# A change to a kernel

A Trainium2 kernel in Tile for eight cores. Each change is traced through the code before it is run; then its result is given, and at the end why.

## The inputs

From the reference program:

~~~python
D_MODEL = 1024
BATCH = 1
SEQ = 2048
DEPTH = 1
CHUNK = 64
Q_BLOCK = 128
MIX_WIDTH = D_MODEL
DIFF_WIDTH = MIX_WIDTH // 2
HGRN_WIDTH = MIX_WIDTH - DIFF_WIDTH
DIFF_HEAD_DIM = 64
DIFF_HEADS = DIFF_WIDTH // (2 * DIFF_HEAD_DIM)
HGRN_EXPAND = 128
HGRN_HEADS = HGRN_WIDTH // HGRN_EXPAND
HGRN_DK = HGRN_EXPAND
HGRN_DV = HGRN_WIDTH // HGRN_HEADS
D_FF = ((8 * D_MODEL + 3 * 256 - 1) // (3 * 256)) * 256
NORM_EPS = 1e-6
IN_WIDTHS = (
    2 * DIFF_HEADS * DIFF_HEAD_DIM,
    2 * DIFF_HEADS * DIFF_HEAD_DIM,
    DIFF_HEADS * 2 * DIFF_HEAD_DIM,
    HGRN_HEADS * HGRN_DK,
    HGRN_HEADS * HGRN_DK,
    HGRN_HEADS * HGRN_DV,
    HGRN_HEADS * HGRN_DV,
)
D_IN = sum(IN_WIDTHS)
SPLIT_POINTS = tuple(int(v) for v in np.cumsum(IN_WIDTHS)[:-1])
kernel_name = "hymba_diffattn_hgrn2_trunk"
_drawn_inputs = setup_float32
def setup_float32(seed: int = 0) -> dict:
    key = jax.random.key(0)
    ks = jax.random.split(key, 17)
    def normal(k, shape, scale):
        return jax.random.normal(k, shape, jnp.float32) * scale
    return {
        "x": normal(ks[0], (BATCH, SEQ, D_MODEL), 1.0),
        "attn_norm_g": 1.0 + normal(ks[1], (DEPTH, D_MODEL), 0.02),
        "w_in": normal(ks[2], (DEPTH, D_MODEL, D_IN), D_MODEL ** -0.5),
        "q_norm_g": 1.0 + normal(ks[3], (DEPTH, DIFF_HEAD_DIM), 0.02),
        "k_norm_g": 1.0 + normal(ks[4], (DEPTH, DIFF_HEAD_DIM), 0.02),
        "lambda_q1": normal(ks[5], (DEPTH, DIFF_HEAD_DIM), 0.1),
        "lambda_k1": normal(ks[6], (DEPTH, DIFF_HEAD_DIM), 0.1),
        "lambda_q2": normal(ks[7], (DEPTH, DIFF_HEAD_DIM), 0.1),
        "lambda_k2": normal(ks[8], (DEPTH, DIFF_HEAD_DIM), 0.1),
        "subln_g": 1.0 + normal(ks[9], (DEPTH, 2 * DIFF_HEAD_DIM), 0.02),
        "lower_bounds": normal(ks[10], (DEPTH, HGRN_HEADS * HGRN_DK), 0.1),
        "hgrn_norm_g": 1.0 + normal(ks[11], (DEPTH, HGRN_DV), 0.02),
        "w_out": normal(ks[12], (DEPTH, MIX_WIDTH, D_MODEL), MIX_WIDTH ** -0.5),
        "ffn_norm_g": 1.0 + normal(ks[13], (DEPTH, D_MODEL), 0.02),
        "w_gate": normal(ks[14], (DEPTH, D_MODEL, D_FF), D_MODEL ** -0.5),
        "w_up": normal(ks[15], (DEPTH, D_MODEL, D_FF), D_MODEL ** -0.5),
        "w_down": normal(ks[16], (DEPTH, D_FF, D_MODEL), D_FF ** -0.5),
    }
def setup_float32(seed=0):
    import zlib
    import numpy as np
    out = dict(_drawn_inputs(seed))
    spreads = {}
    factors = {'q_norm_g': 4.432,
     'k_norm_g': 5.52,
     'lambda_q1': 8.0,
     'lambda_k2': 2.952,
     'subln_g': 4.934,
     'hgrn_norm_g': 6.869,
     'ffn_norm_g': 4.325}
    for name, (base, spread) in spreads.items():
        noise = np.random.default_rng([zlib.crc32(name.encode()), seed]).standard_normal(out[name].shape)
        drawn = base * np.exp(spread * noise) if base else spread * noise
        out[name] = __import__('jax').numpy.asarray(drawn.astype(out[name].dtype))
    for name, factor in factors.items():
        out[name] = (out[name] * factor).astype(out[name].dtype)
    return out
def setup_inputs():
    return {k: jnp.asarray(v).astype(jnp.bfloat16) for k, v in setup_float32(0).items()}
~~~

## The kernel

This version passes the check below.

~~~python
import math
import numpy as np
import ml_dtypes
from concourse import mybir
import concourse.bass as bass
AF = mybir.ActivationFunctionType
ALU = mybir.AluOpType
AX = mybir.AxisListType
BF = mybir.dt.bfloat16
F16 = mybir.dt.float16
F32 = mybir.dt.float32
U16 = mybir.dt.uint16
EPS = 1e-6
BIG = 30000.0
GROUPS = [list(range(8))]
def input_shard_spec():
    return {"x": (None, ("core_a", "core_b", "hbm"), None)}
def _tables():
    s = np.arange(128)[:, None]
    t = np.arange(128)[None, :]
    def level(m):
        return (s // (2 * m) == t // (2 * m)) & (s % (2 * m) < m) & (t % (2 * m) >= m)
    lv = [level(64), level(32), level(16), level(8), (s // 8 == t // 8) & (s <= t)]
    m0 = lv[0].astype(ml_dtypes.bfloat16)
    mk = np.stack(lv[1:], 1).astype(np.uint16)
    ident = np.eye(128)
    blk = (s // 64 == t // 64).astype(np.float64)
    ka = np.zeros((8, 3, 2048), np.float16)
    qa = np.zeros((3, 1024), np.float16)
    b = (np.arange(2048) // 64) % 4
    a = (np.arange(1024) // 64) % 2
    for core in range(8):
        p = core % 2
        ka[core, 0] = 1.0
        for aa in range(2):
            ka[core, 1 + aa] = (b > 2 * p + aa)
    for aa in range(2):
        qa[1 + aa] = np.where(a == aa, -BIG, 0.0)
    wt = np.zeros((8, 72), np.float32)
    for core in range(8):
        for j in range(8):
            for i in range(8):
                wt[core, j * 8 + i] = 1.0 if j < i < core else 0.0
            wt[core, 64 + j] = 0.0 if j < core else 1.0e4
    u = np.uint16
    pk = np.concatenate([blk.astype(ml_dtypes.bfloat16).view(u), ident.astype(ml_dtypes.bfloat16).view(u),
                         (-ident).astype(np.float16).view(u), m0.view(u), mk.reshape(128, 512)], 1)
    ka = np.repeat(ka[:, :, None], 2, 2)
    qa = np.repeat(qa[:, None], 2, 1)
    return dict(idh=ident.astype(np.float16), pk=np.ascontiguousarray(pk), ka=ka, qa=qa, wt=wt)
def kernel(tc, ins, outs):
    nc = tc.nc
    out = outs[0]
    T = {k: nc.inline_tensor(v, name="tab_" + k) for k, v in _tables().items()}
    W_WO, W_WG, W_R1, W_T, W_R3, W_M = 0, 16384, 61440, 106496, 118784, 163840
    A_X, A_HT = W_M, W_M + 4096
    A_KA, A_QA, A_VA = W_M + 8192, W_M + 16384, W_M + 20480
    A_Z = W_M + 24640 + 32
    A_Z = (A_Z + 31) // 32 * 32
    A_MIX = A_HT
    with (
        tc.tile_pool(name="const", bufs=1) as cp,
        tc.tile_pool(name="small", bufs=4) as sp,
        tc.tile_pool(name="map", bufs=1) as mp,
        tc.tile_pool(name="ps", bufs=3, space=bass.MemoryType.PSUM) as pp,
        tc.tile_pool(name="ps2", bufs=5, space=bass.MemoryType.PSUM) as pp2,
    ):
        def mm(shape, dt=F32):
            return pp.tile(shape, dt, name="mm", tag="mm")
        def st(shape, dt=F32):
            return pp2.tile(shape, dt, name="st", tag="st")
        def dup(ap, n):
            return ap.unsqueeze(0).to_broadcast([n] + list(ap.shape))
        def dep(inst, on):
            tc.add_manual_dep(inst.ins, on.ins.name, mybir.DependencyInfo(mybir.DependencyClass.Sync, mybir.DependencyReason.DATA),
                              reason="queue order")
        def at(shape, dt, off, name):
            return mp.tile(shape, dt, name=name, offset=off)
        xt = at([128, 2, 1024], BF, A_X, "xt")
        xd = ins["x"][0].rearrange("(t p) d -> p t d", p=128)
        nc.sync.dma_start(out=xt[:, 0], in_=xd[:, 0])
        nc.sync.dma_start(out=xt[:, 1], in_=xd[:, 1])
        nc.scalar.preload_act_table_set("natural_log_exp_and_others")
        def cload(name, shape, dt, src, eng=None):
            t = cp.tile(shape, dt, name=name)
            (eng or nc.gpsimd).dma_start(out=t[:], in_=src)
            return t
        idh = cload("idh", [128, 128], F16, T["idh"][:], nc.scalar)
        ag = cload("ag", [128, 8], BF, ins["attn_norm_g"][0].rearrange("(k p) -> p k", p=128), nc.scalar)
        wid = ins["w_in"][0].rearrange("(k p) e -> p k e", p=128)
        NQ, NK, NV, NQR, NF, NI, NG = range(7)
        slot = {}
        order = [NK, NQ, NV, NF, NI, NQR, NG]
        for i, n in enumerate(order):
            w = at([128, 8, 512], BF, W_R1 + i * 8192, f"win{n}")
            nc.sync.dma_start(out=w[:, 0:4], in_=wid[:, 0:4, n * 512:(n + 1) * 512])
            nc.sync.dma_start(out=w[:, 4:8], in_=wid[:, 4:8, n * 512:(n + 1) * 512])
            slot[n] = w
        pk = cload("pk", [128, 1024], U16, T["pk"][:], nc.scalar)
        blk, idb, nidh, m0 = (pk[:, i * 128:(i + 1) * 128].bitcast(d) for i, d in enumerate([BF, BF, F16, BF]))
        mk = pk[:, 512:1024].rearrange("p (l n) -> p l n", l=4)
        qg = cp.tile([128, 1], BF, name="qg")
        kg = cp.tile([128, 1], BF, name="kg")
        for g, n in ((kg, "k_norm_g"), (qg, "q_norm_g")):
            for j in range(2):
                nc.gpsimd.dma_start(out=g[j * 64:j * 64 + 64, :], in_=ins[n][0].rearrange("(p o) -> p o", o=1))
        lamv = cp.tile([128, 4, 64], BF, name="lamv")
        for i, n in enumerate(["lambda_q1", "lambda_q2", "lambda_k1", "lambda_k2"]):
            nc.gpsimd.dma_start(out=lamv[:, i], in_=ins[n][0:1, :].to_broadcast([128, 64]))
        sg = cload("sg", [128, 1], BF, ins["subln_g"][0].rearrange("(p o) -> p o", o=1))
        hg = cload("hg", [128, 1], BF, ins["hgrn_norm_g"][0].rearrange("(p o) -> p o", o=1))
        fg = cload("fg", [128, 8], BF, ins["ffn_norm_g"][0].rearrange("(k p) -> p k", p=128))
        pid = nc.gpsimd.partition_id()
        wt = cp.tile([128, 72], F32, name="wt")
        nc.gpsimd.dma_start(out=wt[:], in_=T["wt"][bass.ds(pid, 1), :].to_broadcast([128, 72]))
        sil = []
        KA = at([67, 2, 2048], F16, A_KA, "KA")
        QA = at([67, 2, 1024], F16, A_QA, "QA")
        VA = at([128, 16, 130], BF, A_VA, "VA")
        nc.gpsimd.dma_start(out=KA[64:67], in_=T["ka"][bass.ds(pid, 1)].rearrange("o r j n -> (o r) j n"))
        nc.gpsimd.dma_start(out=QA[64:67], in_=T["qa"][:])
        eps64 = cp.tile([128, 1], F32, name="eps64")
        nc.vector.memset(eps64[:], 64 * EPS)
        eps = cp.tile([128, 1], F32, name="eps")
        nc.vector.memset(eps[:], EPS)
        onesb = cp.tile([128, 128], BF, name="onesb")
        nc.vector.memset(onesb[:], 1.0)
        zb = cp.tile([128, 512], BF, name="zb")
        nc.vector.memset(zb[:], 0.0)
        wp = st([128, 512])
        for _ in range(12):
            nc.tensor.matmul(wp[:], onesb[:], zb[:], start=True, stop=True)
        scm = cp.tile([128, 4, 256], BF, name="scm")
        nc.gpsimd.memset(scm[:], 1.0)
        nc.gpsimd.memset(scm[:, :, 0:1], 0.0)
        hT = at([128, 8, 256], F16, A_HT, "hT")
        for t in range(2):
            junk = at([128, 1024], BF, W_R3 + t * 2048, f"junk{t}")
            xn = at([128, 1024], F16, W_R3 + 4096 + t * 2048, f"xn{t}")
            ss = sp.tile([128, 1], F32, name="ss")
            nc.scalar.activation(junk[:], xt[:, t], AF.Square, accum_out=ss[:])
            ln = sp.tile([128, 1], F32, name="ln")
            nc.scalar.activation(ln[:], ss[:], AF.Ln, scale=1.0 / 1024, bias=eps[:])
            rs = sp.tile([128, 1], F32, name="rs")
            nc.scalar.activation(rs[:], ln[:], AF.Exp, scale=-0.5)
            nc.vector.tensor_scalar(xn[:], xt[:, t], rs[:], None, op0=ALU.mult)
            pt = mm([128, 8, 128], F16)
            for k in range(8):
                nc.tensor.transpose(pt[:, k], xn[:, k * 128:(k + 1) * 128], idh[:])
            hev = nc.vector.tensor_mul(hT[:, :, t * 128:(t + 1) * 128], pt[:],
                                       ag[:].unsqueeze(2).to_broadcast([128, 8, 128]))
        kgf = cp.tile([128, 1], F32, name="kgf")
        qgf = cp.tile([128, 1], F32, name="qgf")
        with tc.issue_after(hev.ins):
            nc.vector.tensor_copy(kgf[:], kg[:])
            nc.vector.tensor_copy(qgf[:], qg[:])
        def projT(n, half):
            ps = st([128, 2, 256])
            for m in range(2):
                c = (half * 2 + m) * 128
                for k in range(8):
                    nc.tensor.matmul(ps[:, m], slot[n][:, k, c:c + 128], hT[:, k], start=(k == 0), stop=(k == 7))
            return ps
        def projN(n, t):
            ps = st([128, 512])
            for k in range(8):
                nc.tensor.matmul(ps[:], hT[:, k, t * 128:(t + 1) * 128], slot[n][:, k], start=(k == 0), stop=(k == 7))
            return ps
        ksrc = at([128, 8, 256], F16, A_Z, "ksrc")
        qsrc = at([128, 8, 128], F16, A_Z + 4096, "qsrc")
        vsrc = at([128, 8, 2, 130], BF, A_Z + 6144, "vsrc")
        nc.gpsimd.memset(vsrc[:, :, :, 128:130], 1.0)
        def qknorm(n, half, gvec):
            ps = projT(n, half)
            o = W_R3 + 8192 + ((half + (0 if n == NK else 2)) % 2) * 6144
            sq = at([128, 2, 256], BF, o, f"sq{n}{half}")
            nc.scalar.activation(sq[:], ps[:], AF.Square)
            p2 = mm([128, 512])
            nc.tensor.matmul(p2[:], blk, sq[:].rearrange("p a b -> p (a b)"), start=True, stop=True)
            rt = at([128, 2, 256], F32, o + 2048, f"rt{n}{half}")
            rtf = rt[:].rearrange("p a b -> p (a b)")
            if n == NK:
                nc.scalar.activation(rtf, p2[:], AF.Ln, scale=1.0 / 64, bias=eps[:])
            else:
                nc.scalar.activation(rtf, p2[:], AF.Ln, bias=eps64[:])
            nc.scalar.activation(rtf, rtf, AF.Exp, scale=-0.5)
            return ps, rt
        for half in range(2):
            ps, rt = qknorm(NK, half, kgf)
            kv = ksrc[:].rearrange("p (h r) n -> p h r n", r=2)
            hs = slice(half * 2, half * 2 + 2)
            nc.vector.scalar_tensor_tensor(kv[:, hs, 0], ps[:], kgf[:], rt[:], op0=ALU.mult, op1=ALU.mult)
            nc.vector.tensor_copy(kv[:, hs, 1], kv[:, hs, 0])
        with tc.collective(replica_groups=GROUPS, shared_outs=[KA[0:64]], sems=1) as cc:
            incs = 0
            for j in range(2):
                incs += cc.remote_dma_broadcast_einops(KA[0:64, j].rearrange("p (r n) -> p r n", r=8), ksrc[j * 64:j * 64 + 64],
                                                       remote_sem=cc.sems[0], rearrange="R p S n -> S p R n")
            cc.wait_inc(cc.sems[0], incs, acquire=[KA[0:64]])
        for half in range(2):
            ps, rt = qknorm(NQ, half, qgf)
            qv = qsrc[:].rearrange("p (h r) n -> p h (r n)", r=2)
            nc.vector.scalar_tensor_tensor(qv[:, half * 2:half * 2 + 2], ps[:], qgf[:], rt[:], op0=ALU.mult, op1=ALU.mult)
        with tc.collective(replica_groups=GROUPS, shared_outs=[QA[0:64]], sems=1) as cc:
            incs = 0
            for j in range(2):
                incs += cc.remote_dma_broadcast_einops(QA[0:64, j].rearrange("p (r n) -> p r n", r=8), qsrc[j * 64:j * 64 + 64],
                                                       remote_sem=cc.sems[0], rearrange="R p S n -> S p R n")
            cc.wait_inc(cc.sems[0], incs, acquire=[QA[0:64]])
        for t in range(2):
            ps = projN(NV, t)
            vv = vsrc[:].rearrange("p (h r) j n -> p h r j n", r=2)
            nc.vector.tensor_copy(vv[:, :, 0, t, 0:128], ps[:].rearrange("p (h n) -> p h n", h=4))
            vcopy = nc.vector.tensor_copy(vv[:, :, 1, t, 0:128], vv[:, :, 0, t, 0:128]).ins
        with tc.collective(replica_groups=GROUPS, shared_outs=[VA[:]], sems=1) as cc:
            inc = cc.remote_dma_broadcast_einops(VA[:].rearrange("p (r j) n -> p r (j n)", r=8), vsrc[:].rearrange("p s j n -> p s (j n)"),
                                                 remote_sem=cc.sems[0], rearrange="R p S n -> S p R n")
            vsend = cc.last_trigger
            cc.wait_inc(cc.sems[0], inc, acquire=[VA[:]])
        with tc.issue_after(vcopy):
            lp = sp.tile([128, 2, 64], F32, name="lp", bufs=1)
            nc.vector.tensor_mul(lp[:], lamv[:, 0:2], lamv[:, 2:4])
            ls = sp.tile([128, 2], F32, name="ls")
            nc.vector.reduce_sum(ls[:], lp[:], axis=AX.X)
            le = sp.tile([128, 2], F32, name="le")
            nc.scalar.activation(le[:], ls[:], AF.Exp)
            nlam = cp.tile([128, 1], F32, name="nlam")
            lam_init = 0.8 - 0.6 * math.exp(-0.3 * 0)
            nc.vector.scalar_tensor_tensor(nlam[:], le[:, 1:2], -lam_init, le[:, 0:1], op0=ALU.add, op1=ALU.subtract)
            sgf = cp.tile([128, 1], F32, name="sgf")
            nc.vector.tensor_scalar(sgf[:], sg[:], 1.0 - lam_init, None, op0=ALU.mult)
            hgf = cp.tile([128, 1], F32, name="hgf")
            nc.vector.tensor_copy(hgf[:], hg[:])
        R = W_R3
        bc = at([128, 4, 256], F32, R, "bc")
        kh = at([128, 4, 256], BF, R + 20480, "kh")
        qh = at([128, 4, 256], BF, R + 22528, "qh")
        gT = at([128, 4, 256], BF, R + 24576, "gT")
        vh = at([128, 2, 512], BF, R + 26624, "vh")
        def fl(t):
            return t[:].rearrange("p a b -> p (a b)")
        fa = at([128, 4, 256], F32, R + 28672, "fa")
        fb = at([128, 4, 256], F32, R + 32768, "fb")
        for half in range(2):
            ps = projT(NF, half)
            nc.vector.tensor_scalar_max(fa[:, half * 2:half * 2 + 2], ps[:], -16.0)
        nc.scalar.activation(fb[:], fa[:], AF.Exp, scale=-1.0)
        nc.scalar.activation(fb[:], fb[:], AF.Ln, bias=1.0)
        nc.vector.tensor_tensor_scan(fl(bc), fl(scm), fl(fb), 0.0, op0=ALU.mult, op1=ALU.add)
        nc.gpsimd.tensor_add(fa[:], fa[:], fb[:])
        nc.scalar.activation(kh[:], fa[:], AF.Exp, scale=-1.0)
        for t in range(2):
            ps = projN(NI, t)
            nc.vector.tensor_copy(vh[:, t], ps[:])
        def silu(n, dst):
            for half in range(2):
                ps = projT(n, half)
                hs = slice(half * 2, half * 2 + 2)
                o = R + 36864 + (half % 2) * 4096
                c = at([128, 2, 256], F32, o, f"slc{n}{half}")
                e = at([128, 2, 256], F32, o + 2048, f"sle{n}{half}")
                nc.vector.tensor_scalar_max(c[:], ps[:], -40.0)
                nc.scalar.activation(e[:], c[:], AF.Exp, scale=-1.0)
                nc.scalar.activation(e[:], e[:], AF.Ln, bias=1.0)
                nc.scalar.activation(e[:], e[:], AF.Exp, scale=-1.0)
                nc.gpsimd.tensor_mul(dst[:, hs], c[:], e[:])
        silu(NQR, qh)
        silu(NG, gT)
        chain = []
        def wload(dst, src, after=None):
            d = nc.sync.dma_start(out=dst, in_=src)
            if len(chain) >= 2:
                dep(d, chain[-2])
            if after is not None:
                dep(d, after)
            chain.append(d)
        wo = at([128, 8, 1024], BF, W_WO, "wo")
        wod = ins["w_out"][0].rearrange("(k p) e -> p k e", p=128)
        for k in range(0, 8, 2):
            wload(wo[:, k:k + 2], wod[:, k:k + 2], after=vsend if k == 0 else None)
        wg = at([128, 8, 2816], BF, W_WG, "wg")
        wgd = ins["w_gate"][0].rearrange("(k p) e -> p k e", p=128)
        for k in range(8):
            for hf in range(2):
                wload(wg[:, k, hf * 1408:(hf + 1) * 1408], wgd[:, k, hf * 1408:(hf + 1) * 1408])
        Dl = at([128, 4, 256], F32, R + 28672, "Dl")
        nc.vector.tensor_sub(Dl[:], bc[:], bc[:, :, 255:256].to_broadcast([128, 4, 256]))
        El = at([128, 4, 256], BF, R + 4096, "El")
        nc.scalar.activation(El[:], Dl[:], AF.Exp)
        kl = at([128, 4, 256], BF, R + 6144, "kl")
        nc.vector.tensor_mul(kl[:], kh[:], El[:])
        pt = mm([128, 2, 4, 128], BF)
        for t in range(2):
            for h in range(4):
                nc.tensor.transpose(pt[:, t, h], kl[:, h, t * 128:(t + 1) * 128], idb)
        kt = at([128, 2, 4, 128], BF, R + 8192, "kt")
        nc.vector.tensor_copy(kt[:], pt[:])
        pu = mm([128, 4, 128])
        for h in range(4):
            for t in range(2):
                nc.tensor.matmul(pu[:, h], kt[:, t, h], vh[:, t, h * 128:(h + 1) * 128], start=(t == 0), stop=(t == 1))
        us = at([128, 520], U16, R + 10240, "us")
        nc.scalar.copy(us[:, 0:512].bitcast(BF), pu[:].rearrange("p a b -> p (a b)"))
        nc.vector.tensor_copy(us[:, 512:520].bitcast(F32), bc[:, :, 255])
        UG = at([128, 8, 520], U16, A_Z, "UG")
        with tc.collective(replica_groups=GROUPS, shared_outs=[UG[:]], sems=1) as cc:
            inc = cc.remote_dma_broadcast_einops(UG[:], us[:], remote_sem=cc.sems[0], repeat="R p f -> S p R f")
            cc.wait_inc(cc.sems[0], inc, acquire=[UG[:]])
        mixT = at([128, 8, 256], BF, A_MIX, "mixT")
        wu = at([128, 8, 2816], BF, W_R1, "wu")
        wud = ins["w_up"][0].rearrange("(k p) e -> p k e", p=128)
        for k in range(8):
            for hf in range(2):
                wload(wu[:, k, hf * 1408:(hf + 1) * 1408], wud[:, k, hf * 1408:(hf + 1) * 1408])
        odT = at([128, 8, 128], BF, W_T + 8192, "odT")
        NP = [0]
        def pass1(c):
            n = 256 * (c + 1)
            qc = slice(c * 128, (c + 1) * 128)
            parts = (n + 511) // 512
            mh = sp.tile([128, 2], F16, name="mh")
            mpt = sp.tile([128, 2, 4], F32, name="mpt") if parts > 1 else None
            for pi in range(parts):
                k0 = pi * 512
                kn = min(512, n - k0)
                for j in range(2):
                    S = st([128, 512])
                    last = k0 + kn == n
                    spans = [(0, kn, 65)] if not last else ([(0, 256, 65)] if kn == 512 else []) + [(kn - 256, 256, 67)]
                    for o, w, kk in spans:
                        nc.tensor.matmul(S[:, o:o + w], QA[0:kk, j, qc], KA[0:kk, j, k0 + o:k0 + o + w], start=True, stop=True)
                    dst = mh[:, j:j + 1] if parts == 1 else mpt[:, j, pi:pi + 1]
                    nc.vector.reduce_max(dst, S[:, 0:kn], axis=AX.X)
            if parts > 1:
                nc.vector.reduce_max(mh[:], mpt[:, :, 0:parts], axis=AX.X)
            pm = mm([128, 2, 128])
            for j in range(2):
                nc.tensor.matmul(pm[64:65, j], mh[:, j:j + 1], nidh, start=True, stop=True)
            nc.scalar.copy(QA[64:65, :, qc], pm[64:65])
        def pass2(c):
            nk = 2 * (c + 1)
            qc = slice(c * 128, (c + 1) * 128)
            po = mm([128, 2, 256])
            for k0 in range(0, nk, 4):
                kn = min(4, nk - k0)
                for j in range(2):
                    S = st([128, 4, 128])
                    P = at([128, 4, 128], BF, W_T + (NP[0] % 8) * 1024, f"P{c}{j}{k0}")
                    NP[0] += 1
                    for k in range(kn):
                        kb = k0 + k
                        kk = 67 if kb >= nk - 2 else 65
                        nc.tensor.matmul(S[:, k], KA[0:kk, j, kb * 128:(kb + 1) * 128], QA[0:kk, j, qc], start=True, stop=True)
                    nc.scalar.activation(P[:, 0:kn], S[:, 0:kn], AF.Exp)
                    for k in range(kn):
                        kb = k0 + k
                        nc.tensor.matmul(po[:, j, 0:130], P[:, k], VA[:, kb], start=(kb == 0 and j == 0), stop=(kb == nk - 1 and j == 1))
            r = sp.tile([128, 2], F32, name="r")
            nc.vector.reciprocal(r[:], po[:, :, 128])
            c1 = sp.tile([128, 1], F32, name="c1")
            nc.vector.tensor_mul(c1[:], r[:, 1:2], nlam[:])
            o0 = sp.tile([128, 128], F32, name="o0", bufs=2)
            nc.scalar.mul(o0[:], po[:, 0, 0:128], r[:, 0:1])
            od = sp.tile([128, 128], F32, name="od", bufs=2)
            nc.vector.scalar_tensor_tensor(od[:], po[:, 1, 0:128], c1[:], o0[:], op0=ALU.mult, op1=ALU.add)
            jk = sp.tile([128, 128], BF, name="jk", bufs=2)
            ss = sp.tile([128, 1], F32, name="ss2")
            nc.scalar.activation(jk[:], od[:], AF.Square, accum_out=ss[:])
            ln = sp.tile([128, 1], F32, name="ln2")
            nc.scalar.activation(ln[:], ss[:], AF.Ln, scale=1.0 / 128, bias=eps[:])
            rs = sp.tile([128, 1], F32, name="rs2")
            nc.scalar.activation(rs[:], ln[:], AF.Exp, scale=-0.5)
            on = sp.tile([128, 128], BF, name="on", bufs=2)
            nc.vector.tensor_scalar(on[:], od[:], rs[:], None, op0=ALU.mult)
            pt = mm([128, 128], BF)
            nc.tensor.transpose(pt[:], on[:], idb)
            nc.vector.tensor_scalar(odT[:, c], pt[:], sgf[:], None, op0=ALU.mult)
        corder = [7, 6, 5, 4, 3, 2, 1, 0]
        pass1(corder[0])
        pass1(corder[1])
        for i, c in enumerate(corder):
            pass2(c)
            if i + 2 < 8:
                pass1(corder[i + 2])
        qb = at([128, 4, 256], BF, R + 18432, "qb")
        Eb = at([128, 4, 256], BF, R + 12288, "Eb")
        nc.scalar.activation(Eb[:], bc[:], AF.Exp, scale=-1.0)
        nc.vector.tensor_mul(qb[:], qh[:], Eb[:])
        KL = [at([128, 1024], BF, R + 4096 + i * 4096, f"KL{i}") for i in range(2)]
        QL = [at([128, 1024], BF, R + 6144 + i * 4096, f"QL{i}") for i in range(2)]
        sc0 = at([128, 4, 256], BF, R + 14336, "sc0")
        sc1 = at([128, 4, 128], BF, R + 16384, "sc1")
        sct = [sc0[:, :, 0:128], sc1[:]]
        def level(li, m):
            nb = 1024 // (2 * m) if m > 4 else 128
            w = 1024 // nb
            b3 = fl(bc).rearrange("p (n w) -> p n w", n=nb)
            D = at([128, nb, w], F32, R + 28672 + (li % 2) * 4096, f"D{li}")
            E = at([128, nb, w], BF, R + 36864 + (li % 2) * 4096, f"E{li}")
            kv, qv, kh3, qh3 = (fl2.rearrange("p (n w) -> p n w", n=nb) for fl2 in (KL[li % 2][:], QL[li % 2][:], fl(kh), fl(qh)))
            if m > 4:
                lo, up = slice(0, m), slice(m, 2 * m)
                rf = b3[:, :, m - 1:m].to_broadcast([128, nb, m])
                nc.gpsimd.tensor_sub(D[:, :, lo], b3[:, :, lo], rf)
                nc.gpsimd.tensor_sub(D[:, :, up], rf, b3[:, :, up])
                nc.scalar.activation(E[:], D[:], AF.Exp)
                nc.vector.tensor_mul(kv[:, :, lo], kh3[:, :, lo], E[:, :, lo])
                nc.vector.tensor_mul(qv[:, :, up], qh3[:, :, up], E[:, :, up])
            else:
                E2 = at([128, nb, w], BF, R + 36864 + 2048 + (li % 2) * 4096, f"F{li}")
                nc.gpsimd.tensor_sub(D[:], b3, b3[:, :, 3:4].to_broadcast([128, nb, w]))
                nc.scalar.activation(E[:], D[:], AF.Exp)
                nc.scalar.activation(E2[:], D[:], AF.Exp, scale=-1.0)
                nc.vector.tensor_mul(kv, kh3, E[:])
                nc.vector.tensor_mul(qv, qh3, E2[:])
            return (x[:].rearrange("p (h n) -> p h n", h=4) for x in (KL[li % 2], QL[li % 2]))
        for i in range(2):
            nc.gpsimd.memset(sct[i], 0.0)
        for li, m in ((0, 4), (1, 128), (2, 8)):
            K4, Q4 = level(li, m)
            if m == 128:
                ps = mm([128, 4, 128])
                for h in range(4):
                    nc.tensor.matmul(ps[:, h], K4[:, h, 0:128], Q4[:, h, 128:256], start=True, stop=True)
                nc.scalar.copy(sc0[:, :, 128:256], ps[:])
                continue
            for t in range(2):
                ps = mm([128, 4, 128])
                for h in range(4):
                    nc.tensor.matmul(ps[:, h], K4[:, h, t * 128:(t + 1) * 128], Q4[:, h, t * 128:(t + 1) * 128], start=True, stop=True)
                nc.vector.copy_predicated(sct[t], mk[:, {4: 3, 8: 2}[m]].unsqueeze(1).to_broadcast([128, 4, 128]), ps[:])
        for li, m in ((3, 64), (4, 32), (5, 16)):
            K4, Q4 = level(li, m)
            for t in range(2):
                ps = mm([128, 4, 128])
                for b0 in range(0, 128, 2 * m):
                    for h in range(4):
                        o = t * 128 + b0
                        nc.tensor.matmul(ps[b0:b0 + m, h, 0:m], K4[:, h, o:o + m], Q4[:, h, o + m:o + 2 * m], start=True, stop=True)
                for b0 in range(0, 128, 2 * m):
                    nc.scalar.copy(sct[t][b0:b0 + m, :, b0 + m:b0 + 2 * m], ps[b0:b0 + m, :, 0:m])
        pr = sp.tile([128, 4, 8, 8], F32, name="pr", bufs=1)
        Bv = UG[:, :, 512:520].bitcast(F32).rearrange("p i h -> p h i")
        for h in range(4):
            nc.gpsimd.tensor_mul(pr[:, h], Bv[:, h].unsqueeze(1).to_broadcast([128, 8, 8]),
                                 wt[:, 0:64].rearrange("p (j i) -> p j i", j=8))
        sm = sp.tile([128, 4, 8], F32, name="sm", bufs=1)
        nc.vector.reduce_sum(sm[:], pr[:], axis=AX.X)
        nc.vector.tensor_add(sm[:], sm[:], wt[:, 64:72].unsqueeze(1).to_broadcast([128, 4, 8]))
        wj = sp.tile([128, 4, 8], F32, name="wj", bufs=1)
        nc.scalar.activation(wj[:], sm[:], AF.Exp, scale=-1.0)
        uw = at([128, 7, 4, 128], BF, R + 28672, "uw")
        psS = mm([128, 512])
        for j in range(7):
            nc.gpsimd.tensor_mul(uw[:, j], UG[:, j, 0:512].bitcast(BF).rearrange("p (h n) -> p h n", h=4),
                                 wj[:, :, j:j + 1].to_broadcast([128, 4, 128]))
        for j in range(7):
            nc.tensor.matmul(psS[:], idb, uw[:, j].rearrange("p h n -> p (h n)"), start=(j == 0), stop=(j == 6))
        S_in = at([128, 4, 128], BF, R + 17408, "S_in")
        nc.scalar.copy(S_in[:].rearrange("p h n -> p (h n)"), psS[:])
        for hp in range(2):
            po = mm([128, 2, 256])
            for hh in range(2):
                h = hp * 2 + hh
                nc.tensor.matmul(po[:, hh], vh[:, 0, h * 128:(h + 1) * 128], sc0[:, h], start=True, stop=False)
                nc.tensor.matmul(po[:, hh, 128:256], vh[:, 1, h * 128:(h + 1) * 128], sc1[:, h], start=False, stop=False)
                nc.tensor.matmul(po[:, hh], S_in[:, h], qb[:, h], start=False, stop=True)
            sq = at([128, 2, 256], BF, R + 36864 + hp * 4096, f"osq{hp}")
            nc.scalar.activation(sq[:], po[:], AF.Square)
            p2 = mm([128, 512])
            nc.tensor.matmul(p2[:], onesb[:], sq[:].rearrange("p a b -> p (a b)"), start=True, stop=True)
            rt = at([128, 2, 256], F32, R + 36864 + 1024 + hp * 4096, f"ort{hp}")
            rtf = rt[:].rearrange("p a b -> p (a b)")
            nc.scalar.activation(rtf, p2[:], AF.Ln, scale=1.0 / 128, bias=eps[:])
            nc.scalar.activation(rtf, rtf, AF.Exp, scale=-0.5)
            nc.gpsimd.tensor_mul(rt[:], rt[:], gT[:, hp * 2:hp * 2 + 2])
            nc.vector.scalar_tensor_tensor(mixT[:, 4 + hp * 2:6 + hp * 2], po[:], hgf[:], rt[:], op0=ALU.mult, op1=ALU.mult)
        with tc.collective(replica_groups=GROUPS, shared_outs=[mixT[:, 0:4]], sems=1) as cc:
            inc = cc.remote_dma_broadcast_einops(mixT[:, 0:4].rearrange("p h (r n) -> p (h r) n", r=2), odT[:],
                                                 remote_sem=cc.sems[0], rearrange="R p S n -> S p R n")
            cc.wait_inc(cc.sems[0], inc, acquire=[mixT[:, 0:4]])
        wd = at([128, 22, 1024], BF, W_R3, "wd")
        wdd = ins["w_down"][0].rearrange("(k p) e -> p k e", p=128)
        for k in range(0, 22, 2):
            wload(wd[:, k:k + 2], wdd[:, k:k + 2])
        x1 = at([128, 2, 1024], F32, A_Z, "x1")
        h2T = at([128, 2, 8, 128], BF, A_KA + 11264, "h2T")
        S4 = [[st([128, 512]) for hf in range(2)] for t in range(2)]
        def wout(t, ks):
            for hf in range(2):
                for k in ks:
                    nc.tensor.matmul(S4[t][hf][:], mixT[:, k, t * 128:(t + 1) * 128], wo[:, k, hf * 512:(hf + 1) * 512],
                                     start=(k == 4), stop=(k == 3))
        wout(0, range(4, 8))
        wout(1, range(4, 8))
        for t in range(2):
            wout(t, range(4))
            for hf in range(2):
                nc.vector.tensor_add(x1[:, t, hf * 512:(hf + 1) * 512], S4[t][hf][:], xt[:, t, hf * 512:(hf + 1) * 512])
            junk = at([128, 1024], BF, W_T + t * 2048, f"junkf{t}")
            ss = sp.tile([128, 2], F32, name="ssf")
            for hf in range(2):
                hs = slice(hf * 512, (hf + 1) * 512)
                nc.scalar.activation(junk[:, hs], x1[:, t, hs], AF.Square, accum_out=ss[:, hf:hf + 1])
            s2 = sp.tile([128, 1], F32, name="s2f")
            nc.vector.tensor_add(s2[:], ss[:, 0:1], ss[:, 1:2])
            ln = sp.tile([128, 1], F32, name="ln")
            nc.scalar.activation(ln[:], s2[:], AF.Ln, scale=1.0 / 1024, bias=eps[:])
            rs = sp.tile([128, 1], F32, name="rs")
            nc.scalar.activation(rs[:], ln[:], AF.Exp, scale=-0.5)
            xn = at([128, 1024], BF, W_T + 4096 + t * 2048, f"xnf{t}")
            pt = mm([128, 8, 128], BF)
            for hf in range(2):
                hs = slice(hf * 512, (hf + 1) * 512)
                nc.vector.tensor_scalar(xn[:, hs], x1[:, t, hs], rs[:], None, op0=ALU.mult)
                for k in range(hf * 4, hf * 4 + 4):
                    nc.tensor.transpose(pt[:, k], xn[:, k * 128:(k + 1) * 128], idb)
            nc.vector.tensor_mul(h2T[:, t], pt[:], fg[:].unsqueeze(2).to_broadcast([128, 8, 128]))
        outv = out[0].rearrange("(r t p) c -> t p r c", r=8, t=2)
        for t in range(2):
            ff = at([128, 22, 128], BF, A_KA + t * 5632, f"ff{t}")
            for f0 in range(0, 22, 4):
                fn = min(4, 22 - f0)
                pg = st([128, 4, 128])
                pu = st([128, 4, 128])
                for f in range(fn):
                    fc = slice((f0 + f) * 128, (f0 + f + 1) * 128)
                    for k in range(8):
                        nc.tensor.matmul(pg[:, f], wg[:, k, fc], h2T[:, t, k], start=(k == 0), stop=(k == 7))
                for f in range(fn):
                    fc = slice((f0 + f) * 128, (f0 + f + 1) * 128)
                    for k in range(8):
                        nc.tensor.matmul(pu[:, f], wu[:, k, fc], h2T[:, t, k], start=(k == 0), stop=(k == 7))
                sl = at([128, 4, 128], BF, W_T + 8192 + (f0 // 4 % 2) * 1024, f"sl{t}{f0}")
                nc.scalar.activation(sl[:, 0:fn], pg[:, 0:fn], AF.Silu)
                nc.vector.tensor_mul(ff[:, f0:f0 + fn], pu[:, 0:fn], sl[:, 0:fn])
            cuts = [0, 512, 1024] if t == 0 else [0, 384, 768, 1024]
            for i, (c0, c1) in enumerate(zip(cuts, cuts[1:])):
                w = c1 - c0
                S = mm([128, 512])
                for f in range(22):
                    nc.tensor.matmul(S[:, 0:w], ff[:, f], wd[:, f, c0:c1], start=(f == 0), stop=(f == 21))
                y = at([128, 512], BF, W_T + 10240 + i % 2 * 1024, f"y{t}{i}")
                nc.vector.tensor_add(y[:, 0:w], S[:, 0:w], x1[:, t, c0:c1])
                ev = at([128, 8, w], BF, W_WO + i % 2 * 8192, f"ev{t}{i}")
                with tc.collective(replica_groups=GROUPS, shared_outs=[ev[:]], sems=1) as cc:
                    inc = cc.remote_dma_broadcast_einops(ev[:], y[:, 0:w], remote_sem=cc.sems[0], repeat="R p f -> S p R f")
                    cc.wait_inc(cc.sems[0], inc, acquire=[ev[:]])
                nc.sync.dma_start(out=outv[t][:, :, c0:c1], in_=ev[:])
~~~

## The check

Each version is built for the chip and then run in the instruction-level simulator with its race detector on. The run must end, and the outputs must be finite and agree with the reference within bounds. A version can fail by a data race, a semaphore race, a deadlock, NaN or inf, wrong values, a read of memory that it has not written, or a refusal by the build. The simulator fills memory that was never written with NaN and refuses most reads of bytes that still belong to an earlier tile. Tile gives a tile its slot at its first write; tiles of one tag take their slots in the order in which the code first writes them, while other ready work may be reordered; a deadlock over slots is found when the kernel is built. The race detector takes semaphore waits and drains, with what follows from them, as order. Queue order serves between TensorE's matmuls and transposes, except in the row-tile case below; on another engine it does not order a compute instruction's write after an earlier compute instruction's read, whatever the distance. It also counts as data races, when nothing orders them, two engines on one PSUM bank and 32-partition quadrant, reads included; two matmuls from different row tiles of one tiling mode into one bank and quadrant; and two Pool instructions in which different Q7 cores both read or both write the same 16 partitions, the cores being counted from each operand's start partition. A wait on an engine's compute instruction covers its earlier compute instructions. Most reads of SBUF or PSUM bytes last written under another tensor's name are refused, padding included.

## Change 1, to the kernel above

~~~diff
--- before.py
+++ after.py
@@ -62,20 +62,24 @@
         tc.tile_pool(name="const", bufs=1) as cp,
         tc.tile_pool(name="small", bufs=4) as sp,
         tc.tile_pool(name="map", bufs=1) as mp,
-        tc.tile_pool(name="ps", bufs=3, space=bass.MemoryType.PSUM) as pp,
-        tc.tile_pool(name="ps2", bufs=5, space=bass.MemoryType.PSUM) as pp2,
+        tc.tile_pool(name="ps", bufs=1, space=bass.MemoryType.PSUM) as pp,
     ):
-        def mm(shape, dt=F32):
-            return pp.tile(shape, dt, name="mm", tag="mm")
-        def st(shape, dt=F32):
-            return pp2.tile(shape, dt, name="st", tag="st")
-        def dup(ap, n):
-            return ap.unsqueeze(0).to_broadcast([n] + list(ap.shape))
+        def ring(tag, bufs):
+            return lambda shape, dt=F32: pp.tile(shape, dt, name=tag, tag=tag, bufs=bufs)
+        st, po_, mm, hg_ = ring("st", 4), ring("po", 2), ring("mm", 1), ring("hg", 1)
         def dep(inst, on):
             tc.add_manual_dep(inst.ins, on.ins.name, mybir.DependencyInfo(mybir.DependencyClass.Sync, mybir.DependencyReason.DATA),
                               reason="queue order")
         def at(shape, dt, off, name):
             return mp.tile(shape, dt, name=name, offset=off)
+        chain = []
+        def wload(dst, src, after=None):
+            d = nc.sync.dma_start(out=dst, in_=src)
+            if len(chain) >= 3:
+                dep(d, chain[-3])
+            if after is not None:
+                dep(d, after)
+            chain.append(d)
         xt = at([128, 2, 1024], BF, A_X, "xt")
         xd = ins["x"][0].rearrange("(t p) d -> p t d", p=128)
         nc.sync.dma_start(out=xt[:, 0], in_=xd[:, 0])
@@ -93,8 +97,8 @@
         order = [NK, NQ, NV, NF, NI, NQR, NG]
         for i, n in enumerate(order):
             w = at([128, 8, 512], BF, W_R1 + i * 8192, f"win{n}")
-            nc.sync.dma_start(out=w[:, 0:4], in_=wid[:, 0:4, n * 512:(n + 1) * 512])
-            nc.sync.dma_start(out=w[:, 4:8], in_=wid[:, 4:8, n * 512:(n + 1) * 512])
+            for hf in range(2):
+                wload(w[:, hf * 4:hf * 4 + 4], wid[:, hf * 4:hf * 4 + 4, n * 512:(n + 1) * 512])
             slot[n] = w
         pk = cload("pk", [128, 1024], U16, T["pk"][:], nc.scalar)
         blk, idb, nidh, m0 = (pk[:, i * 128:(i + 1) * 128].bitcast(d) for i, d in enumerate([BF, BF, F16, BF]))
@@ -144,7 +148,7 @@
             rs = sp.tile([128, 1], F32, name="rs")
             nc.scalar.activation(rs[:], ln[:], AF.Exp, scale=-0.5)
             nc.vector.tensor_scalar(xn[:], xt[:, t], rs[:], None, op0=ALU.mult)
-            pt = mm([128, 8, 128], F16)
+            pt = po_([128, 8, 128], F16)
             for k in range(8):
                 nc.tensor.transpose(pt[:, k], xn[:, k * 128:(k + 1) * 128], idh[:])
             hev = nc.vector.tensor_mul(hT[:, :, t * 128:(t + 1) * 128], pt[:],
@@ -175,7 +179,7 @@
             o = W_R3 + 8192 + ((half + (0 if n == NK else 2)) % 2) * 6144
             sq = at([128, 2, 256], BF, o, f"sq{n}{half}")
             nc.scalar.activation(sq[:], ps[:], AF.Square)
-            p2 = mm([128, 512])
+            p2 = po_([128, 512])
             nc.tensor.matmul(p2[:], blk, sq[:].rearrange("p a b -> p (a b)"), start=True, stop=True)
             rt = at([128, 2, 256], F32, o + 2048, f"rt{n}{half}")
             rtf = rt[:].rearrange("p a b -> p (a b)")
@@ -191,32 +195,29 @@
             hs = slice(half * 2, half * 2 + 2)
             nc.vector.scalar_tensor_tensor(kv[:, hs, 0], ps[:], kgf[:], rt[:], op0=ALU.mult, op1=ALU.mult)
             nc.vector.tensor_copy(kv[:, hs, 1], kv[:, hs, 0])
-        with tc.collective(replica_groups=GROUPS, shared_outs=[KA[0:64]], sems=1) as cc:
-            incs = 0
-            for j in range(2):
-                incs += cc.remote_dma_broadcast_einops(KA[0:64, j].rearrange("p (r n) -> p r n", r=8), ksrc[j * 64:j * 64 + 64],
-                                                       remote_sem=cc.sems[0], rearrange="R p S n -> S p R n")
-            cc.wait_inc(cc.sems[0], incs, acquire=[KA[0:64]])
         for half in range(2):
             ps, rt = qknorm(NQ, half, qgf)
             qv = qsrc[:].rearrange("p (h r) n -> p h (r n)", r=2)
             nc.vector.scalar_tensor_tensor(qv[:, half * 2:half * 2 + 2], ps[:], qgf[:], rt[:], op0=ALU.mult, op1=ALU.mult)
-        with tc.collective(replica_groups=GROUPS, shared_outs=[QA[0:64]], sems=1) as cc:
-            incs = 0
-            for j in range(2):
-                incs += cc.remote_dma_broadcast_einops(QA[0:64, j].rearrange("p (r n) -> p r n", r=8), qsrc[j * 64:j * 64 + 64],
-                                                       remote_sem=cc.sems[0], rearrange="R p S n -> S p R n")
-            cc.wait_inc(cc.sems[0], incs, acquire=[QA[0:64]])
         for t in range(2):
             ps = projN(NV, t)
             vv = vsrc[:].rearrange("p (h r) j n -> p h r j n", r=2)
             nc.vector.tensor_copy(vv[:, :, 0, t, 0:128], ps[:].rearrange("p (h n) -> p h n", h=4))
             vcopy = nc.vector.tensor_copy(vv[:, :, 1, t, 0:128], vv[:, :, 0, t, 0:128]).ins
-        with tc.collective(replica_groups=GROUPS, shared_outs=[VA[:]], sems=1) as cc:
-            inc = cc.remote_dma_broadcast_einops(VA[:].rearrange("p (r j) n -> p r (j n)", r=8), vsrc[:].rearrange("p s j n -> p s (j n)"),
-                                                 remote_sem=cc.sems[0], rearrange="R p S n -> S p R n")
+        with tc.collective(replica_groups=GROUPS, shared_outs=[KA[0:64], QA[0:64], VA[:]], sems=3) as cc:
+            ki = qi = 0
+            for j in range(2):
+                ki += cc.remote_dma_broadcast_einops(KA[0:64, j].rearrange("p (r n) -> p r n", r=8), ksrc[j * 64:j * 64 + 64],
+                                                     remote_sem=cc.sems[0], rearrange="R p S n -> S p R n")
+            for j in range(2):
+                qi += cc.remote_dma_broadcast_einops(QA[0:64, j].rearrange("p (r n) -> p r n", r=8), qsrc[j * 64:j * 64 + 64],
+                                                     remote_sem=cc.sems[1], rearrange="R p S n -> S p R n")
+            vi = cc.remote_dma_broadcast_einops(VA[:].rearrange("p (r j) n -> p r (j n)", r=8), vsrc[:].rearrange("p s j n -> p s (j n)"),
+                                                remote_sem=cc.sems[2], rearrange="R p S n -> S p R n")
             vsend = cc.last_trigger
-            cc.wait_inc(cc.sems[0], inc, acquire=[VA[:]])
+            cc.wait_inc(cc.sems[0], ki, acquire=[KA[0:64]])
+            cc.wait_inc(cc.sems[1], qi, acquire=[QA[0:64]])
+            cc.wait_inc(cc.sems[2], vi, acquire=[VA[:]])
         with tc.issue_after(vcopy):
             lp = sp.tile([128, 2, 64], F32, name="lp", bufs=1)
             nc.vector.tensor_mul(lp[:], lamv[:, 0:2], lamv[:, 2:4])
@@ -266,14 +267,6 @@
                 nc.gpsimd.tensor_mul(dst[:, hs], c[:], e[:])
         silu(NQR, qh)
         silu(NG, gT)
-        chain = []
-        def wload(dst, src, after=None):
-            d = nc.sync.dma_start(out=dst, in_=src)
-            if len(chain) >= 2:
-                dep(d, chain[-2])
-            if after is not None:
-                dep(d, after)
-            chain.append(d)
         wo = at([128, 8, 1024], BF, W_WO, "wo")
         wod = ins["w_out"][0].rearrange("(k p) e -> p k e", p=128)
         for k in range(0, 8, 2):
@@ -289,13 +282,13 @@
         nc.scalar.activation(El[:], Dl[:], AF.Exp)
         kl = at([128, 4, 256], BF, R + 6144, "kl")
         nc.vector.tensor_mul(kl[:], kh[:], El[:])
-        pt = mm([128, 2, 4, 128], BF)
+        pt = hg_([128, 2, 4, 128], BF)
         for t in range(2):
             for h in range(4):
                 nc.tensor.transpose(pt[:, t, h], kl[:, h, t * 128:(t + 1) * 128], idb)
         kt = at([128, 2, 4, 128], BF, R + 8192, "kt")
         nc.vector.tensor_copy(kt[:], pt[:])
-        pu = mm([128, 4, 128])
+        pu = hg_([128, 4, 128])
         for h in range(4):
             for t in range(2):
                 nc.tensor.matmul(pu[:, h], kt[:, t, h], vh[:, t, h * 128:(h + 1) * 128], start=(t == 0), stop=(t == 1))
@@ -340,7 +333,7 @@
         def pass2(c):
             nk = 2 * (c + 1)
             qc = slice(c * 128, (c + 1) * 128)
-            po = mm([128, 2, 256])
+            po = po_([128, 2, 256])
             for k0 in range(0, nk, 4):
                 kn = min(4, nk - k0)
                 for j in range(2):
@@ -419,20 +412,20 @@
         for li, m in ((0, 4), (1, 128), (2, 8)):
             K4, Q4 = level(li, m)
             if m == 128:
-                ps = mm([128, 4, 128])
+                ps = hg_([128, 4, 128])
                 for h in range(4):
                     nc.tensor.matmul(ps[:, h], K4[:, h, 0:128], Q4[:, h, 128:256], start=True, stop=True)
                 nc.scalar.copy(sc0[:, :, 128:256], ps[:])
                 continue
             for t in range(2):
-                ps = mm([128, 4, 128])
+                ps = hg_([128, 4, 128])
                 for h in range(4):
                     nc.tensor.matmul(ps[:, h], K4[:, h, t * 128:(t + 1) * 128], Q4[:, h, t * 128:(t + 1) * 128], start=True, stop=True)
                 nc.vector.copy_predicated(sct[t], mk[:, {4: 3, 8: 2}[m]].unsqueeze(1).to_broadcast([128, 4, 128]), ps[:])
         for li, m in ((3, 64), (4, 32), (5, 16)):
             K4, Q4 = level(li, m)
             for t in range(2):
-                ps = mm([128, 4, 128])
+                ps = hg_([128, 4, 128])
                 for b0 in range(0, 128, 2 * m):
                     for h in range(4):
                         o = t * 128 + b0
@@ -450,7 +443,7 @@
         wj = sp.tile([128, 4, 8], F32, name="wj", bufs=1)
         nc.scalar.activation(wj[:], sm[:], AF.Exp, scale=-1.0)
         uw = at([128, 7, 4, 128], BF, R + 28672, "uw")
-        psS = mm([128, 512])
+        psS = hg_([128, 512])
         for j in range(7):
             nc.gpsimd.tensor_mul(uw[:, j], UG[:, j, 0:512].bitcast(BF).rearrange("p (h n) -> p h n", h=4),
                                  wj[:, :, j:j + 1].to_broadcast([128, 4, 128]))
@@ -459,7 +452,7 @@
         S_in = at([128, 4, 128], BF, R + 17408, "S_in")
         nc.scalar.copy(S_in[:].rearrange("p h n -> p (h n)"), psS[:])
         for hp in range(2):
-            po = mm([128, 2, 256])
+            po = hg_([128, 2, 256])
             for hh in range(2):
                 h = hp * 2 + hh
                 nc.tensor.matmul(po[:, hh], vh[:, 0, h * 128:(h + 1) * 128], sc0[:, h], start=True, stop=False)
@@ -467,7 +460,7 @@
                 nc.tensor.matmul(po[:, hh], S_in[:, h], qb[:, h], start=False, stop=True)
             sq = at([128, 2, 256], BF, R + 36864 + hp * 4096, f"osq{hp}")
             nc.scalar.activation(sq[:], po[:], AF.Square)
-            p2 = mm([128, 512])
+            p2 = hg_([128, 512])
             nc.tensor.matmul(p2[:], onesb[:], sq[:].rearrange("p a b -> p (a b)"), start=True, stop=True)
             rt = at([128, 2, 256], F32, R + 36864 + 1024 + hp * 4096, f"ort{hp}")
             rtf = rt[:].rearrange("p a b -> p (a b)")
@@ -509,7 +502,7 @@
             rs = sp.tile([128, 1], F32, name="rs")
             nc.scalar.activation(rs[:], ln[:], AF.Exp, scale=-0.5)
             xn = at([128, 1024], BF, W_T + 4096 + t * 2048, f"xnf{t}")
-            pt = mm([128, 8, 128], BF)
+            pt = po_([128, 8, 128], BF)
             for hf in range(2):
                 hs = slice(hf * 512, (hf + 1) * 512)
                 nc.vector.tensor_scalar(xn[:, hs], x1[:, t, hs], rs[:], None, op0=ALU.mult)
@@ -537,7 +530,7 @@
             cuts = [0, 512, 1024] if t == 0 else [0, 384, 768, 1024]
             for i, (c0, c1) in enumerate(zip(cuts, cuts[1:])):
                 w = c1 - c0
-                S = mm([128, 512])
+                S = po_([128, 512])
                 for f in range(22):
                     nc.tensor.matmul(S[:, 0:w], ff[:, f], wd[:, f, c0:c1], start=(f == 0), stop=(f == 21))
                 y = at([128, 512], BF, W_T + 10240 + i % 2 * 1024, f"y{t}{i}")
~~~

### Trace

1. The diff, hunk by hunk.
- Pools: `ps` (3 banks) and `ps2` (5 banks) become one pool, with `ring("st", 4), ring("po", 2), ring("mm", 1), ring("hg", 1)`; `dup` goes.
- `chain` and `wload` move up, with lag 3 instead of 2; the 14 `win` loads now use `wload`.
- The norm transposes `pt` go from `mm` to `po`; `p2` in `qknorm` goes to `po`.
- Three collectives (KA, QA, VA) become one, with `sems=3`.
- HGRN: `pt`, `pu`, the level `ps` for m = 4, 128, 8 and for 64, 32, 16, `psS`, and in the `hp` loop both `po` and `p2`, go to `hg`.
- `pass2` takes `po` from `po_`; `pm` in `pass1` stays on `mm`. The FFN `pt` and `S` go to `po`.

2. Pool space. 4 + 2 + 1 + 1 = 8 slots. Each tile is at most 2 KiB per partition: `[128, 8, 128]` F16 is 2048 bytes, `[128, 512]` F32 is 2048, `[128, 2, 4, 128]` BF is 2048. The PSUM page gives 8 banks per partition, so the banks are exactly filled and nothing is refused for space. The name `hg_` does not shadow the tile `hg`, and `po_` does not shadow the local `po`. The removed `dup` has no caller in the printed code.

3. The load chain. Does lag 3 create a cycle? `dep(d, chain[-3])` always points to an earlier load, from load 3 onward. The first 14 entries are the `win` halves. The load of `wo` at k = 0 depends on chain entry 11 and on `vsend`; `vsend` needs `vsrc`, which needs `win2` (chain entries 4 and 5). No edge points forward. Loads into reused bytes such as `wu` over `W_R1` are ordered by tile release, apart from the chain.

4. The merged collective. Waits: `cc.sems[0]` by `ki` (two broadcasts), `cc.sems[1]` by `qi` (two), `cc.sems[2]` by `vi` (one). Each semaphore has its own remote sends and one wait, with the matching `acquire`. Could the count of one buffer be met by increments of another? No: the three indices differ in the `remote_sem` arguments. The removed waits, on `incs` twice and `inc` once, reappear as these three. Rows 64 to 66 of KA and QA come from separate loads, outside the shared ranges. How the builder expands the collective is not printed.

5. Ring `po`, early part. Norm `pt` for t = 0 and t = 1 take two slots, each released after `hev`'s multiply. `qknorm` then asks for `p2` four times; each is released after its `Ln` activation reads it, and `ps` lies in `st`. For half 0, `ps` (st) lives until `scalar_tensor_tensor`, whose other operand `rt` needs `p2` (po): two different rings, so no loop. `st` holds 4.

6. Rings in the attention. `pass1` holds `S` tiles in `st`, each freed by `reduce_max`, and `pm` in `mm`, freed by `nc.scalar.copy(QA[64:65, :, qc], pm[64:65])`. `pass2` holds one `po` while `S` tiles cycle through `st`, freed by the `Exp`. The per-block transpose `pt = mm([128, 128], BF)` takes `mm`, freed by the `odT` write. First trip: c = 7, parts = 4, eight `S` tiles, one `pm`. Middle trip c = 4: nk = 10, k0 = 0, 4, 8, six `S` tiles. Last c = 0: nk = 2, two `S`. Within `mm`, does `pt` wait for something after it? The tag's order is pm(7), pm(6), pt(7), pm(5), pt(6) and so on; pt(7) needs `po` of block 7, which needs the new row of QA from pm(7). It points backward only, so it progresses.

7. Ring `hg`, before the output loop. First `pt`: eight transposes, read by `nc.vector.tensor_copy(kt[:], pt[:])`. Then `pu` writes after release of `pt`; its operand `kt` is that copy's result, so `pt` is finished by then. Released by the `us` copy. Level tiles: m = 4 gives t = 0 and t = 1, each freed by `copy_predicated`; m = 128 one, freed by `nc.scalar.copy(sc0[:, :, 128:256], ps[:])`; m = 8 two; 64, 32 and 16 two each, freed by scalar copies. Each has one lifetime that ends before the next tile's need. `psS`: seven matmuls, freed by the `S_in` copy. One slot serves all of these, merely one after the other.

8. Ring `hg` in the output loop, hp = 0. `po = hg_([128, 2, 256])` takes the one slot at its first matmul, once `psS` is released by the `S_in` copy. Its readers are `nc.scalar.activation(sq[:], po[:], AF.Square)` and, later, `nc.vector.scalar_tensor_tensor(mixT[:, 4 + hp * 2:6 + hp * 2], po[:], hgf[:], rt[:], ...)`. Between them stands `p2 = hg_([128, 512])`, written by `nc.tensor.matmul(p2[:], onesb[:], sq[:]...)`.

Is there a second slot for `p2`? The tag `hg` has bufs = 1 from `ring("hg", 1)`, passed as `bufs=bufs`, and `p2` carries the same tag. So the first write of `p2` must wait for the release of `po`, which depends on every accessor of `po`, the `scalar_tensor_tensor` among them.

That instruction reads `rt`. `rt` is written by `nc.scalar.activation(rtf, p2[:], AF.Ln, ...)`, then `Exp`, then the Pool multiply by `gT`. The `Ln` needs the matmul into `p2`. Hence: `p2` matmul, after release of `po`, after the mixT write, after `rt`, after the `p2` matmul. A closed cycle of four edges.

Could reordering break it? No reorder removes a data edge in it: the mixT write truly reads both `po` and `rt`. Tiles of one tag are first written in code order, so `p2` cannot precede `po` either, and it needs `sq`, made from `po`. Before the change both used `mm` of 3 buffers, so `p2` had its own bank.

9. Remaining places. `S4` takes four `st` tiles, the whole ring: each is freed by its `x1` add, and before that nothing else asks `st`. The FFN `pt` on `po` comes twice and is freed by `h2T`. FFN `pg` and `pu` take two `st` each, `S` one `po`. No second cycle appears: `pu` is read with `sl`, which comes from `pg`, and two slots of four suffice. None of these is reached.

10. Weighing. The cycle in step 8 is certain on every schedule and lies in slot allocation, so it is met when the kernel is built, before any simulated race or value. The collective merge and the chain close on their own lines. The forecast is a deadlock over the single `hg` slot between `po` and `p2` at hp = 0.

Verdict before the run: it deadlocks (chance of passing: 2 in 100).

### Result

The version deadlocked.

~~~text
concourse.bass_interp.DeadlockException: Deadlock detected!
Tile hg_1574 (needed by I-1575, InstMatmult from kernel.py::464) is waiting for a slot of tag 'hg' (without tag= or offset=, a tile's tag is its name) of pool 'ps' (bufs=1); all of that tag's slots are held by hg_1565.
Tile ev00_2109 (needed by I-2110, InstRemoteDMABroadcastHostgenTriggerAnt from kernel.py::539) is waiting for a slot of tag 'offset=0 bytes=8192 bufs=1 align_bytes=32' of pool 'map' (bufs=1); live tiles on the bytes of that tag's free slots: wo_545.
If the tiles on a line above must be live at the same time, raise bufs= for their tag or give some of them another tag.
If tiles on the same bytes must be live at the same time, give one of them other bytes, for example with offset= or a larger ring window.
Core 0, ins I-1577, InstActivation from kernel.py::467 deadlocked waiting for instruction I-1575, InstMatmult from kernel.py::464 to complete in instruction I-1577
Core 0, ins I-1578, InstActivation from kernel.py::468 deadlocked waiting for instruction I-1577, InstActivation from kernel.py::467 to complete in instruction I-1578
Core 0, ins I-1579, InstTensorTensor from kernel.py::469 deadlocked waiting for instruction I-1578, InstActivation from kernel.py::468 to complete in instruction I-1579
Core 0, ins I-1580, InstTensorScalarPtr from kernel.py::470 deadlocked waiting for instruction I-1578, InstActivation from kernel.py::468 to complete in instruction I-1580
Core 0, ins I-1580, InstTensorScalarPtr from kernel.py::470 deadlocked waiting for instruction I-1579, InstTensorTensor from kernel.py::469 to complete in instruction I-1580
Core 0, ins I-1582, InstMatmult from kernel.py::458 deadlocked waiting for instruction I-1575, InstMatmult from kernel.py::464 to start in instruction I-1582
Core 0, ins I-1583, InstMatmult from kernel.py::459 deadlocked waiting for instruction I-1575, InstMatmult from kernel.py::464 to start in instruction I-1583
[cut]
~~~

## Trying a fix

Step 8 found it. hg_1565 is po at hp = 0, hg_1574 is p2, and I-1575 is the matmul into p2; bufs=1 holds them apart. The ev00 line follows, since wo_545 awaits the output projection. p2 needs a ring other than its po's; mm's last attention tile is already finished.

~~~diff
--- before.py
+++ after.py
@@ -461,5 +461,5 @@
             sq = at([128, 2, 256], BF, R + 36864 + hp * 4096, f"osq{hp}")
             nc.scalar.activation(sq[:], po[:], AF.Square)
-            p2 = hg_([128, 512])
+            p2 = mm([128, 512])
             nc.tensor.matmul(p2[:], onesb[:], sq[:].rearrange("p a b -> p (a b)"), start=True, stop=True)
             rt = at([128, 2, 256], F32, R + 36864 + 1024 + hp * 4096, f"ort{hp}")
~~~

With p2 on mm, its matmul no longer waits for the mixT write that reads po. Both p2 tiles come after the last pt of pass2, which odT frees, and Ln frees each p2, so one slot suffices. The banks stay 4 + 2 + 1 + 1 = 8, and no later tile uses mm. The remaining risk is a race in the merged collective or in the feed-forward part, which the deadlock would have hidden. Chance of passing: 88 in 100.

The patched version passed the check.

The pass confirms that `p2` off the `hg` ring ends the deadlock and that the check finds no second fault behind it; the patched version was not run on a chip. It cures the fault. Given up is part of the HGRN split: both `p2` tiles now follow the attention's last `pt` in the tag `mm`. Moving the `hp` loop's `po` to `po_` and leaving `p2` on `hg` would also separate them, but was not tried.

## Why change 1 failed

Tile gives a slot back only after every access of the tile in it. A tile whose last reader needs a value computed from a second tile must therefore not share a one-buffer tag with that tile if the second is written later in the tag. The other order is harmless: `pu` needs `kt`, computed from the earlier `pt` of the same tag, and `pt` is already released. The rule is that of the tile framework, and the slot line of the message shows it. In the original kernel both tiles used `mm`, where three buffers left room for the second.

On a chip. The build stops while the instructions are being ordered, so no program exists and nothing reaches a chip.

The trace in hindsight. The forecast before the first run was right, and step 8 decided it. Step 9 miscounts in passing: `pg` and `pu` take one `st` tile each per group, two together and not two each, which leaves its conclusion standing.

The recounts hold: 8 slots, 14 early loads, chain entry 11 as the one the first `wo` load depends on, four `p2` tiles in `qknorm`, and the 8, 6 and 2 `S` tiles. Step 4 could not rest on the builder's expansion of the collective, which is not printed. The first result settles step 8; the patched version shows that the rings, the chain and the merged collective elsewhere build and pass together.

To carry over. When a change moves PSUM tiles into a one-buffer tag, check the tiles of that tag in the order of their first writes: if any access of an earlier tile needs a value computed from a later one, the single slot deadlocks.
